# A change to a kernel

A Trainium2 kernel in raw Bass. Each change is traced through the code before it is run; then its result is given, and at the end why.

## The inputs

From the reference program:

~~~python
D_MODEL = 1024
BATCH = 1
SEQ = 256
DEPTH = 2
D_FF = 2816
FFN_RES_SCALE = 0.5
RMS_EPS = 1e-6
PLE_DIM = 256
QBLK = 128
A_HEADS = 8
A_KV_HEADS = 2
A_GROUP = A_HEADS // A_KV_HEADS
A_HEAD_DIM = 64
WINDOW = 128
B_HEADS = 8
B_Q_LORA = 256
B_KV_LORA = 128
B_NOPE_DIM = 64
B_ROPE_DIM = 32
B_V_DIM = 64
ROPE_THETA = 10000.0
C_HEADS = 16
C_HEAD_DIM = 64
FORGET_BIAS_CENTER = 3.0
N_EVEN = (DEPTH + 1) // 2
N_ODD = DEPTH // 2
EVEN_IN_SPLITS = (A_HEADS * A_HEAD_DIM, A_KV_HEADS * A_HEAD_DIM, A_KV_HEADS * A_HEAD_DIM, B_Q_LORA, B_KV_LORA, B_ROPE_DIM)
EVEN_IN_DIM = A_HEADS * A_HEAD_DIM + 2 * A_KV_HEADS * A_HEAD_DIM + B_Q_LORA + B_KV_LORA + B_ROPE_DIM
EVEN_MIX_DIM = A_HEADS * A_HEAD_DIM + B_HEADS * B_V_DIM
ODD_MIX_DIM = C_HEADS * C_HEAD_DIM
ODD_IN_DIM = 3 * ODD_MIX_DIM + C_HEADS
DEPTH_2 = 1
N_MEM = 256
EPS = 1e-6
NEG = -1e30
MOBA_HEADS = 8
MOBA_HD = 64
MOBA_WIDTH = MOBA_HEADS * MOBA_HD
MOBA_BLOCK = 256
MOBA_TOPK = 3
Q_CHUNK = 128
GMLP_GROUPS = 8
def setup_inputs(seed=0):
    out = dict(first_inputs(seed))
    for name, value in second_inputs(seed + 1).items():
        if name != "x":
            out[name + "_2"] = value
    return out
def setup_inputs(seed=0):
    import zlib
    import numpy as np
    out = dict(_drawn_inputs(seed))
    spreads = {}
    factors = {'ple_norm': 2.811,
     'ev_sinks': 3.7,
     'ev_cq_norm': 4.412,
     'ev_ckv_norm': 3.123,
     'norm_mix_g_2': 4.866,
     'gmlp_norm_g_2': 8.0,
     'norm_xa_g_2': 8.0,
     'norm_mem_g_2': 8.0,
     'norm_ffn_g_2': 30.88,
     'final_g_2': 31.968}
    for name, (base, spread) in spreads.items():
        noise = np.random.default_rng([zlib.crc32(name.encode()), seed]).standard_normal(out[name].shape)
        drawn = base * np.exp(spread * noise) if base else spread * noise
        out[name] = __import__('jax').numpy.asarray(drawn.astype(out[name].dtype))
    for name, factor in factors.items():
        out[name] = (out[name] * factor).astype(out[name].dtype)
    return out
~~~

## The kernel

This version passes the check below. Parts that the changes do not touch are left out, as marked.

~~~python
from contextlib import ExitStack
import concourse.bass as bass
from concourse import mybir
import numpy as np
F32 = mybir.dt.float32
F32R = mybir.dt.float32r
U32 = mybir.dt.uint32
BF16 = mybir.dt.bfloat16
F16 = mybir.dt.float16
ACT = mybir.ActivationFunctionType
ALU = mybir.AluOpType
AX = mybir.AxisListType.X
P = 128
T, D = 256, 1024
NT, KC = T // P, D // P
BLK, UB = 512, 4
FF, FC = 2816, 256
NFC = FF // FC
# ... lines 19 to 27 left out
HEADS_P, NKEYS, TOPK = 8, 128, 16
# ... lines 29 to 33 left out
RING = 3
# ... lines 35 to 41 left out
def stream_plan():
    ffn = NFC * 3
    plan = []
    for l in range(DEPTH):
        plan.append((f"ffa{l}", ffn))
        if l == 0:
            plan += [("ev_in", 6), ("uq", 1), ("ukv", 1), ("ev_out", units(D, D))]
        else:
            plan += [("od_in", units(D, 3 * D)), ("od_out", units(D, D))]
        plan += [(f"ffb{l}", ffn), (f"ple_proj{l}", 1), (f"ple_gate{l}", units(D, D))]
    plan += [("in2", units(D, 4608)), ("moba", units(512, D)), ("gmlp", units(512, D)),
             ("xkv", units(D, D)), ("out2", units(D, D)), ("xq", units(D, 512)), ("xo", units(512, D)),
             ("peer_q", units(D, 2048)), ("peer", NKEYS // EC * 4)]
# ... lines 55 to 92 left out
class Signal:
    def __init__(self, sem):
        self.sem, self.count, self.value, self.counted = sem, 0, {}, False
    def mark(self, *name):
        self.count += 1
        self.value[name] = self.count
        return self.sem, 1
    def also(self, *name):
        self.value[name] = self.count
# ... lines 102 to 110 left out
def build(nc, a, stop=None):
    with ExitStack() as ctx:
# ... lines 113 to 116 left out
        pe_done, act_done = Signal(sem("pe_done")), Signal(sem("act_done"))
        dve_done, pool_done = Signal(sem("dve_done")), Signal(sem("pool_done"))
        unit_loaded = [sem(f"unit_loaded{i}") for i in range(RING)]
        consts_loaded, more_consts_loaded, gains_loaded = sem("consts_loaded"), sem("more_consts_loaded"), sem("gains_loaded")
        x_loaded, x_begun = [sem(f"x_loaded{i}") for i in range(2)], sem("x_begun")
# ... lines 122 to 129 left out
        raw = sb("raw", [RING, UB, BLK])
        w_hi, w_lo = sb("w_hi", [RING, UB, BLK], F32R), sb("w_lo", [RING, UB, BLK], F32R)
        h = sb("h", [NT, D])
        x_both, a_both = sb("x_both", [KC, 2, T], F32R), sb("a_both", [EC, 2, T], F32R)
        x_hi, x_lo = x_both[:, :, 0, :], x_both[:, :, 1, :]
# ... lines 135 to 145 left out
        banks = ctx.enter_context(nc.psum_tensor("banks", [P, 8, BLK], F32))
        bank = [banks[:, b, :] for b in range(8)]
        ACC, BACK = (0, 1, 2, 3), 6
        def gu(c):
            return (0, 1) if c == 1 else (4, 5)
# ... lines 151 to 161 left out
        def gain(name, k):
            return gains[:, GAINS[name][0] + k:GAINS[name][0] + k + 1]
        def rstd(t, col=0):
            return small[:, col + 4 + t:col + 5 + t]
        def h_tile(t):
# ... lines 167 to 172 left out
        def f32(ap):
            return ap.bitcast(F32)
# ... lines 175 to 178 left out
        first, at = {}, 0
# ... lines 180 to 195 left out
        def load_unit(sp, u):
            if u - RING in plain:
                sp.wait_ge(*pe_done["used", u - RING])
            elif u >= RING:
                sp.wait_ge(*dve_done["w_lo", u - RING])
            size = P * UB * BLK
            sp.dma_start(raw[:, u % RING, :, :].rearrange("p b n -> p (b n)"),
                         a["w"][stored[u] * size:(stored[u] + 1) * size].rearrange("(p n) -> p n", p=P)).then_inc(unit_loaded[u % RING], 16)
        def split_hi(act, u):
            if u < N_UNITS and u not in plain:
                act.wait_ge(unit_loaded[u % RING], 16 * (u // RING + 1))
                if u >= RING:
                    act.wait_ge(*pe_done["used", u - RING])
                act.activation(w_hi[:, u % RING, :, :], raw[:, u % RING, :, :], ACT.Copy).then_inc(*act_done.mark("w_hi", u))
        def split_lo(e, u):
            if u < N_UNITS and u not in plain:
                e.wait_ge(*act_done["w_hi", u])
                e.tensor_tensor(w_lo[:, u % RING, :, :], raw[:, u % RING, :, :], f32(w_hi[:, u % RING, :, :]),
                                ALU.subtract).then_inc(*dve_done.mark("w_lo", u))
# ... lines 215 to 221 left out
        def split_hi_chunk(act, u, b):
            act.wait_ge(chunk_loaded[u][b], 16)
            act.activation(w_hi[:, u, b, :], raw[:, u, b, :], ACT.Copy).then_inc(*act_done.mark("w_hi", u, b))
            if b == UB - 1:
                act_done.also("w_hi", u)
        def split_lo_chunk(dve, u, b):
            dve.wait_ge(*act_done["w_hi", u, b])
            dve.tensor_tensor(w_lo[:, u, b, :], raw[:, u, b, :], f32(w_hi[:, u, b, :]),
                              ALU.subtract).then_inc(*dve_done.mark("w_lo", u, b))
            if b == UB - 1:
                dve_done.also("w_lo", u)
        def take(pe, u):
            pe.wait_ge(*act_done["w_hi", u])
            pe.wait_ge(*dve_done["w_lo", u])
            return u % RING
        def product(pe, out, s, b, width, hi, lo, start, stop):
            pe.matmul(out, hi, w_hi[:, s, b, 0:width], start=start, stop=False)
            pe.matmul(out, hi, w_lo[:, s, b, 0:width], start=False, stop=False)
            return pe.matmul(out, lo, w_hi[:, s, b, 0:width], start=False, stop=stop)
        def transpose_to(pe, out, src):
            return pe.transpose(out, src, ident[0:src.shape[0], 0:src.shape[0]])
        def wait_h(e, prev, half):
            if prev is None:
                e.wait_ge(x_loaded[half], 16)
            else:
                e.wait_ge(*dve_done["h", prev, half])
        def tensor_lift(pe, key, src, k0, chunks, b):
# ... lines 249 to 252 left out
            last.then_inc(*pe_done.mark("lift", key, k0))
        def scalar_lift(act, key, k0, chunks, b, gain_of, hi):
            act.wait_ge(*pe_done["lift", key, k0])
            for k in range(k0, min(k0 + 2, chunks)):
                act.activation(hi[:, k, :], bank[b][:, (k - k0) * T:(k - k0 + 1) * T], ACT.Copy,
                               scale=gain_of(k) if gain_of else 1.0).then_inc(*act_done.mark("lift_hi", key, k))
            act_done.also("lift_hi", key, k0)
        def vector_lift(dve, key, k0, chunks, b, gain_of, hi, lo):
            dve.wait_ge(*act_done["lift_hi", key, k0])
            for k in range(k0, min(k0 + 2, chunks)):
                part = bank[b][:, (k - k0) * T:(k - k0 + 1) * T]
                if gain_of:
                    dve.scalar_tensor_tensor(lo[:, k, :], part, gain_of(k), f32(hi[:, k, :]), ALU.mult,
                                             ALU.subtract).then_inc(*dve_done.mark("lift_lo", key, k))
                else:
                    dve.tensor_tensor(lo[:, k, :], part, f32(hi[:, k, :]),
                                      ALU.subtract).then_inc(*dve_done.mark("lift_lo", key, k))
            dve_done.also("lift_lo", key, k0)
        def wait_lift(pe, key, k):
            if k % 2 == 0:
# ... lines 273 to 336 stand in the diff
                    act.wait_ge(*act_done["square", key, t - 1])
                act.activation(junk[:, 0:width], src(t), ACT.Square,
                               accum_out=small[:, col + t:col + t + 1]).then_inc(*act_done.mark("square", key, t))
        def vector_mean(dve, key, width, col):
            dve.wait_ge(*act_done["square", key, 1])
            dve.tensor_scalar(small[:, col + 2:col + 4], small[:, col:col + 2], 1.0 / width, EPS,
# ... lines 343 to 347 left out
        def tensor_normed(pe, key, prev, part, banks=(6, 7, 2, 3)):
            wait_h(pe, prev, part)
            for i in (0, 1):
                tensor_lift(pe, key, h_chunk, 4 * part + 2 * i, KC, banks[2 * part + i])
        def scalar_normed(act, key, part, name, prev, banks=(6, 7, 2, 3), meanwhile=None):
            for i in (0, 1):
                scalar_lift(act, key, 4 * part + 2 * i, KC, banks[2 * part + i], lambda k: gain(name, k), x_hi)
            if part:
                wait_h(act, prev, 1)
                scalar_squares(act, key, h_tile, D, 0)
# ... lines 358 to 360 left out
        def vector_normed(dve, key, part, name, banks=(6, 7, 2, 3)):
            for i in (0, 1):
                vector_lift(dve, key, 4 * part + 2 * i, KC, banks[2 * part + i], lambda k: gain(name, k), x_hi, x_lo)
            if part:
                vector_mean(dve, key, D, 0)
# ... lines 366 to 368 left out
        def x_at(first=0):
            return (lambda k: x_hi[:, first + k, :]), (lambda k: x_lo[:, first + k, :])
        def a_at(first=0):
            return (lambda k: a_hi[:, first + k, :]), (lambda k: a_lo[:, first + k, :])
        def mixed_at():
            return ((lambda k: a_hi[:, k, :] if k < 4 else x_hi[:, k, :]),
                    (lambda k: a_lo[:, k, :] if k < 4 else x_lo[:, k, :]))
        def tensor_plain_unit(pe, u, operand, ks, pair, width, base, name):
            pe.wait_ge(unit_loaded[u % RING], 16 * (u // RING + 1))
            for t in range(NT):
                for k in ks:
                    last = pe.matmul(bank[pair[t]][:, 0:width], operand(k)[:, t * P:(t + 1) * P],
                                     raw[:, u % RING, base + k - ks[0], 0:width], start=k == ks[0], stop=k == ks[-1])
                last.then_inc(*pe_done.mark("block", *name, t))
            pe_done.also("used", u)
        def tensor_unit(pe, u, operand, chunks, ks, pair, width, base=0, ready=None, between=None, name=None):
            hi, lo = operand
            s = u % RING
            for t in range(NT):
                if t == 1 and between:
                    between()
                for k in ks:
                    if ready and t == 0:
                        ready(k)
                    last = product(pe, bank[pair[t]][:, 0:width], s, base + k - ks[0], width, hi(k)[:, t * P:(t + 1) * P],
                                   lo(k)[:, t * P:(t + 1) * P], k == 0, k == chunks - 1)
                last.then_inc(*pe_done.mark("unit", u, t))
                if name:
                    pe_done.also("block", *name, t)
            pe_done.also("used", u)
        def tensor_to_h(pe, stage, u0, operand, chunks, ready, hand, begun=False):
            for n in range(2):
                pair = ((6, 7) if begun else (4, 5), (0, 1))[n]
                for i, k0 in enumerate(range(0, chunks, UB)):
# ... lines 403 to 407 left out
                    take(pe, u)
                    tensor_unit(pe, u, operand, chunks, range(k0, k0 + UB), pair, BLK, ready=ready if n == 0 else None,
                                between=hand if n and chunks == UB else None,
                                name=(stage, n) if k0 + UB == chunks else None)
        def tensor_begun_rest(pe, stage, u, att, t, c):
            if t == 0 and c == 0:
                take(pe, u)
            pe.wait_ge(*dve_done["o_lo", att, UB * t + c])
            last = product(pe, bank[6 + t][:, :], u % RING, c, BLK, x_hi[:, 4 + c, t * P:(t + 1) * P],
                           x_lo[:, 4 + c, t * P:(t + 1) * P], False, c == UB - 1)
            if c == UB - 1:
                last.then_inc(*pe_done.mark("block", stage, 0, t))
                if t:
                    pe_done.also("used", u)
        def tensor_begin(pe, u, att, i):
            t, k = i // UB, i % UB
            if not i:
                take(pe, u)
            pe.wait_ge(*dve_done["o_lo", att, i])
            last = product(pe, bank[6 + t][:, :], u % RING, k, BLK, a_hi[:, k, t * P:(t + 1) * P], a_lo[:, k, t * P:(t + 1) * P],
# ... lines 428 to 430 left out
            if i == NT * UB - 1:
                pe_done.also("used", u)
# ... lines 433 to 438 left out
        def vector_to_h(dve, stage, n, begun=False):
            pair = ((6, 7) if begun else (4, 5), (0, 1))[n]
            for t in range(NT):
                dve.wait_ge(*pe_done["block", stage, n, t])
                cols = h[:, t, n * BLK:(n + 1) * BLK]
                dve.tensor_tensor(cols, bank[pair[t]][:, :], cols, ALU.add).then_inc(*dve_done.mark("h", stage, n, t))
            dve_done.also("h", stage, n)
        def ffn_up(n, c):
            return first[n] + (2 * c if c < 2 else 3 * c - 2)
# ... lines 448 to 454 stand in the diff
                if t == 1 and between:
                    between()
                for k in range(UB):
                    kk = i * UB + k
                    if ready and t == 0:
                        ready(kk)
                    last = product(pe, bank[gu(c)[t]][:, :], s, k, BLK, x_hi[:, kk, t * P:(t + 1) * P],
                                   x_lo[:, kk, t * P:(t + 1) * P], kk == 0, kk == KC - 1)
                last.then_inc(*pe_done.mark("unit", u, t))
                if i == 1:
                    pe_done.also("up", key, c, t)
            pe_done.also("used", u)
        def tensor_down_half(pe, key, c, half):
            s = ffn_down(key, c) % RING
# ... lines 469 to 474 left out
        def take_down(pe, key, c):
            take(pe, ffn_down(key, c))
# ... lines 477 to 494 left out
        def vector_back(dve, key, c, quarters):
# ... lines 496 to 498 left out
                    dve.wait_ge(*dve_done["mid", key, c, 1])
                rows = slice(q * BLOCK, (q + 1) * BLOCK)
                src = mid[rows, :, b * FC:(b + 1) * FC].rearrange("p t (f o j) -> p t f o j", f=2, j=BLOCK)
                for o in range(P // BLOCK):
                    dst = turned[o * BLOCK:(o + 1) * BLOCK, b, :, :].rearrange("p f (t o i) -> p t f o i", t=NT, i=BLOCK)
                    last = dve.transpose(dst[:, :, :, q, :], src[:, :, :, o, :])
# ... lines 505 to 513 stand in the diff
                tensor_up_half(pe, n, 1, 0, first[n] + 1)
# ... lines 515 to 522 stand in the diff
                    pe.wait_ge(*dve_done["mid", n, 0 if c == 2 else c - 1, t])
                tensor_up_half(pe, n, c, 0, ffn_up(n, c), free=free)
                tensor_up_half(pe, n, c, 1, ffn_up(n, c) + 1)
                take_down(pe, n, c - 2)
                for half in range(2):
                    tensor_down_half(pe, n, c - 2, half)
                pe_done.also("used", ffn_down(n, c - 2))
            tensor_back(pe, n, NFC - 1)
            for half in range(2):
                for c in (NFC - 2, NFC - 1):
# ... lines 533 to 535 left out
                    if half == 1:
                        pe_done.also("used", ffn_down(n, c))
                    if half == 1 and c == NFC - 2:
                        hand()
        def scalar_ffn(act, n, prev, hand):
            def silu(c):
                for t in range(NT):
                    act.wait_ge(*pe_done["up", n, c, t])
                    act.activation(gated[:, 2 * (c % 2) + t, :], bank[gu(c)[t]][:, 0:FC], ACT.Silu,
                                   scale=rstd(t)).then_inc(*act_done.mark("silu", n, c, t))
            def hi(c):
                b = c % 2
                act.wait_ge(*(pe_done if turned_by_tensor(c) else dve_done)["back", n, c])
                if c >= 2:
                    act.wait_ge(*pe_done["down", n, c - 2, 1])
                act.activation(a_hi[:, 2 * b:2 * b + 2, :], back_at(c),
                               ACT.Copy).then_inc(*act_done.mark("a_hi", n, c))
# ... lines 553 to 560 stand in the diff
            if n not in CROSSED:
                silu(0)
            for c in range(1, NFC):
                split_hi(act, ffn_up(n, c) + LEAD)
                if n in CROSSED and c == 1:
                    silu(0)
                split_hi(act, ffn_up(n, c) + 1 + LEAD)
# ... lines 568 to 575 left out
        def vector_ffn(dve, n, prev, hand):
            def both(c):
                for t in range(NT):
                    dve.wait_ge(*act_done["silu", n, c, t])
                    dve.scalar_tensor_tensor(mid[:, t, c % 2 * FC:(c % 2 + 1) * FC], bank[gu(c)[t]][:, FC:2 * FC], rstd(t),
                                             gated[:, 2 * (c % 2) + t, :], ALU.mult,
                                             ALU.mult).then_inc(*dve_done.mark("mid", n, c, t))
            def lo(c):
                b = c % 2
                dve.wait_ge(*act_done["a_hi", n, c])
                dve.tensor_tensor(a_lo[:, 2 * b:2 * b + 2, :], back_at(c), f32(a_hi[:, 2 * b:2 * b + 2, :]),
                                  ALU.subtract).then_inc(*dve_done.mark("a_lo", n, c))
# ... lines 588 to 595 stand in the diff
            if n not in CROSSED:
                both(0)
            for c in range(1, NFC):
                if n not in CROSSED or c > 1:
                    vector_back(dve, n, c - 1, (0, 1))
                split_lo(dve, ffn_up(n, c) + LEAD)
# ... lines 602 to 616 left out
        def vector_acc_to_h(dve, stage, key, c, scale, half):
# ... lines 618 to 622 left out
            dve_done.also("h", stage, half)
        ple_in, ple_gate = view(14848, 2, T), view(15360, NT, D)
        PLE_BANKS, PROJ_BANKS, GATE_BANKS = (6, 7, 1, 3), ((4, 5), (0, 2)), ((6, 7), (1, 3))
        def tensor_ple(pe, l, prev, hand):
            key, g0, p0 = f"ple{l}", first[f"ple_gate{l}"], first[f"ple_proj{l}"]
            take(pe, p0)
# ... lines 629 to 634 left out
            for n in range(2):
                for i in range(2):
# ... lines 637 to 639 left out
                    take(pe, u)
                    tensor_unit(pe, u, x_at(), KC, range(4 * i, 4 * i + 4), GATE_BANKS[n], BLK,
                                ready=(lambda k: wait_lift(pe, key, k)) if n == 0 else None, name=(key, n) if i else None)
        def scalar_ple_start(act, l, prev):
            act.wait_ge(p_loaded, 16 * (l + 1))
            act.wait_ge(*pe_done["used", ffn_down(f"ffb{l}", NFC - 2)])
            act.activation(a_hi[:, 2:4, :], ple_in, ACT.Copy).then_inc(*act_done.mark("ple_a_hi", l))
# ... lines 647 to 663 left out
        def vector_ple_start(dve, l):
            dve.wait_ge(*act_done["ple_a_hi", l])
            dve.tensor_tensor(a_lo[:, 2:4, :], ple_in, f32(a_hi[:, 2:4, :]),
                              ALU.subtract).then_inc(*dve_done.mark("ple_a_lo", l))
            vector_normed(dve, f"ple{l}", 0, f"ple{l}", PLE_BANKS)
        def vector_ple(dve, l, hand):
            key, g0, p0 = f"ple{l}", first[f"ple_gate{l}"], first[f"ple_proj{l}"]
            def adds(n):
# ... lines 672 to 680 left out
                dve_done.also("h", key, n)
# ... lines 682 to 702 left out
        def turned_out(e, by, key, i, places, b, scale):
            e.wait_ge(*pe_done["turn", key, i])
            for r0, r1, c0, c1, place in places:
                if by == 0:
                    last = e.activation(place, bank[b][r0:r1, c0:c1], ACT.Copy, scale=scale)
# ... lines 708 to 718 left out
        def scale_out(e, t, psum, place, col=0):
            if t == 0:
                return e.activation(place, psum, ACT.Copy, scale=rstd(t, col))
# ... lines 722 to 732 left out
        class Attention:
# ... lines 734 to 812 left out
            def scalar_out(self, act, r):
                act.wait_ge(*pe_done["values", self.key, r])
                for hi, lo, psum in self.outs(r):
                    last = act.activation(hi, psum, ACT.Copy)
                last.then_inc(*act_done.mark("o_hi", self.key, r))
            def scalar_weights(self, act, r):
                m = 2 * len(self.keys(self.steps[r][0]))
                act.wait_ge(*pe_done["weights", self.key, r])
                act.activation(ext[:, r % 2, 0:m * P], bank[2 + r % 2][:, 0:m * P],
                               ACT.Copy).then_inc(*act_done.mark("weights", self.key, r))
# ... lines 823 to 833 left out
            def vector_step(self, dve, s):
# ... lines 835 to 866 left out
                if self.at(s) and sink is not None:
                    dve.wait_ge(*dve_done["low", key, s])
                    dve.tensor_tensor(self.col(3, s), self.col(1, s), sink[:, h0:h0 + 2],
                                      ALU.subtract).then_inc(*dve_done.mark("gap", key, s))
# ... lines 871 to 879 left out
            def vector_out(self, dve, r):
                dve.wait_ge(*act_done["o_hi", self.key, r])
                for hi, lo, psum in self.outs(r):
                    last = dve.tensor_tensor(lo, psum, f32(hi), ALU.subtract)
# ... lines 884 to 897 left out
        def rotate(dve, key, x1, x2, cos, sin, t1, t2):
# ... lines 899 to 905 left out
            dve.tensor_tensor(x1, x1, t2, ALU.subtract).then_inc(*dve_done.mark("rot5", key))
# ... lines 907 to 937 left out
        def tensor_even(pe, prev, hand):
            e0, uq, ukv, o0 = first["ev_in"], first["uq"], first["ukv"], first["ev_out"]
            for at, n in enumerate((2, 1, 0)):
                pair, width = PIN_BANKS[n], EV_WIDTHS[n]
                for i in range(2):
# ... lines 943 to 952 left out
                    take(pe, u)
                    tensor_unit(pe, u, x_at(), KC, range(4 * i, 4 * i + 4), pair, width,
                                ready=(lambda k: wait_lift(pe, "mix0", k)) if n == 2 else None,
                                between=(lambda: tensor_normed(pe, "mix0", prev, 1)) if n == 2 and i == 0 else None,
                                name=("ev", n) if i else None)
            pe.wait_ge(*act_done["lift_hi", "cq", 0])
# ... lines 959 to 964 left out
            pe.wait_ge(*act_done["lift_hi", "ckv", 0])
# ... lines 966 to 1027 left out
        def scalar_even(act, prev, hand):
# ... lines 1029 to 1033 left out
            act.activation(ident_bf, ident, ACT.Copy)
            act.activation(causal_bf, const("causal")[:, P:T], ACT.Copy)
            act.wait_ge(alibi_loaded, 16)
            act.activation(one_j.bitcast(BF16), one_i, ACT.Copy).then_inc(*act_done.mark("masks"))
# ... lines 1038 to 1047 left out
            scalar_lift(act, "cq", 0, 2, 0, lambda k: gain("cq", k), latents)
            scalar_lift(act, "ckv", 0, 1, 1, lambda k: gain("ckv", k), latents[:, 2:3, :])
# ... lines 1050 to 1117 left out
        def pool_even(pool):
            pool.wait_ge(*dve_done["mid", "ffa0", 3, 1])
# ... lines 1120 to 1153 left out
        def tensor_odd(pe, prev, hand):
            o0 = first["od_in"]
            def unit(i):
                n, k0, u = i // 2, 4 * (i % 2), o0 + crossed(i)
                take(pe, u)
# ... lines 1159 to 1161 left out
                tensor_unit(pe, u, x_at(), KC, range(k0, k0 + 4), PAIRS_C[n], BLK,
                            ready=(lambda k: wait_lift(pe, "mix1", k)) if n == 0 else None,
# ... lines 1164 to 1170 left out
            for k in range(KC):
                last = pe.matmul(bank[0][0:2 * HEADS_C, 0:T], f_both[:, k, :, :].rearrange("p s h -> p (s h)"), x_hi[:, k, :],
                                 start=k == 0, stop=k == KC - 1)
                if k < KC - 1:
                    pe.matmul(bank[0][0:HEADS_C, 0:T], f_hi[:, k, :], x_lo[:, k, :], start=False, stop=False)
                if k == KC - 2:
                    pe.matmul(bank[0][0:HEADS_C, 0:T], f_hi[:, KC - 1, :], x_lo[:, KC - 1, :], start=False, stop=False)
# ... lines 1178 to 1233 left out
        def scalar_odd(act, prev, hand):
            o0 = first["od_in"]
            act.wait_ge(wf_loaded, 16)
            act.activation(f_hi[:, :, :], f_raw, ACT.Copy).then_inc(*act_done.mark("f_hi"))
# ... lines 1238 to 1269 left out
        def vector_odd(dve, hand):
            o0 = first["od_in"]
            dve.wait_ge(*act_done["f_hi"])
            dve.tensor_tensor(f_lo[:, :, :], f_raw, f32(f_hi[:, :, :]), ALU.subtract).then_inc(*dve_done.mark("f_lo"))
# ... lines 1274 to 1294 left out
            dve.tensor_tensor(lf, z, lf, ALU.subtract).then_inc(*dve_done.mark("forget", "logf"))
# ... lines 1296 to 1365 left out
        def tensor_moba_lift(pe, prev, part):
            wait_h(pe, prev, part)
# ... lines 1368 to 1383 left out
        def tensor_moba(pe, prev, hand):
            m0, mo, gm, kv, o2 = (first[n] for n in ("in2", "moba", "gmlp", "xkv", "out2"))
            def unit(i):
# ... lines 1387 to 1392 left out
                tensor_unit(pe, u, x_at(), KC, range(k0, k0 + 4), PAIRS_M[n], BLK,
                            ready=(lambda k: wait_lift(pe, "mix2", k)) if n == 0 else None,
# ... lines 1395 to 1440 left out
            def memory_half(n, u, meanwhile=None):
                for i in range(2):
                    take(pe, u + i)
                    tensor_unit(pe, u + i, x_at(), KC, range(4 * i, 4 * i + 4), ((4, 5), (0, 1))[n], BLK,
                                ready=(lambda k: wait_lift(pe, "mem", k)) if n == 0 else None, name=("mem", n) if i else None)
# ... lines 1446 to 1449 left out
            for n in range(2):
# ... lines 1451 to 1454 left out
                tensor_unit(pe, kv + n, a_at(), 4, range(4), MB_BANKS[n], BLK,
                            ready=(lambda k: wait_lift(pe, "uz", k)) if n == 0 else None, name=("mb", n))
            def lift_gates(part):
                pe.wait_ge(*dve_done["weighed", "mb", part])
# ... lines 1459 to 1462 left out
            for n in range(2):
                for i in range(2):
# ... lines 1465 to 1473 left out
                    tensor_unit(pe, u, x_at(), KC, range(4 * i, 4 * i + 4), ((4, 5), (0, 1))[n], BLK,
                                ready=(lambda k: wait_lift(pe, "gates", k)) if n == 0 else None,
# ... lines 1476 to 1678 left out
        def tensor_cross(pe, prev, hand):
# ... lines 1680 to 1687 left out
            def out_part(t, ks):
                for k in ks:
                    last = product(pe, bank[6 + t][:, :], xo % RING, k, BLK, a_hi[:, k, t * P:(t + 1) * P],
                                   a_lo[:, k, t * P:(t + 1) * P], k == 0, k == UB - 1)
                return last
            take(pe, q0)
# ... lines 1694 to 1698 left out
            take(pe, q0 + 1)
            queries(1, 0, range(4, 8)).then_inc(*pe_done.mark("block", "xq", 0, 0))
            queries(0, 1, range(2, 4)).then_inc(*pe_done.mark("used", q0))
# ... lines 1702 to 1707 left out
            pe_done.also("used", q0 + 1)
# ... lines 1709 to 1717 left out
            take(pe, xo)
# ... lines 1719 to 1729 left out
            pe_done.also("used", xo)
# ... lines 1731 to 1734 left out
        def scalar_cross(act, prev, hand):
# ... lines 1736 to 1746 left out
            act.activation(place, psum, ACT.Copy, scale=DX ** -0.5).then_inc(*act_done.mark("turned", "qx", 1))
# ... lines 1748 to 1820 left out
        second_hi = (x_hi[:, EC:KC, :], x_hi[:, 0:EC, :], a_hi[:, :, :])
        second_lo = (x_lo[:, EC:KC, :], x_lo[:, 0:EC, :], a_lo[:, :, :])
        scaled_h = shaped(one_i, NT, D)
        wide_hi, wide_lo = (x_hi[:, 0:EC, :], a_hi[:, :, :]), (x_lo[:, 0:EC, :], a_lo[:, :, :])
# ... lines 1825 to 1844 left out
        def tensor_scores(pe, n):
            pe.wait_ge(*act_done["turned", ("peer", n), 2])
            pe.wait_ge(keys_loaded, 16)
            for t in range(NT):
                if n:
                    pe.wait_ge(*act_done["scores", n - 1, t])
                if n in (1, 2):
                    pe.wait_ge(*dve_done["lift_lo", ("scaled", 2 - n), 2])
# ... lines 1853 to 1859 left out
        def scalar_scores(act, n):
            for t in range(NT):
                act.wait_ge(*pe_done["scores", n, t])
                l0 = t * 16 + PER * n
                act.activation(scores[:, l0:l0 + PER, :], bank[2 + t][:, :].rearrange("p (a b) -> p a b", a=PER),
                               ACT.Copy).then_inc(*act_done.mark("scores", n, t))
# ... lines 1866 to 1902 left out
        def vector_ranks(dve):
            dve.wait_ge(*dve_done["found", ("pairs", N_BLK - 1), True])
            dve.tensor_tensor(buf["expv"], value, value[:, :, 0:1].broadcast_to([P, n_pairs, TOPK]),
                              ALU.subtract).then_inc(*dve_done.mark("routed", "less"))
# ... lines 1907 to 1940 left out
        def vector_gather(dve, side, to):
# ... lines 1942 to 1948 left out
            dve_done.also("routed", to)
        def vector_rest(dve):
            dve.wait_ge(*act_done["routed", "weight"])
            dve.scalar_tensor_tensor(routed[:, 3, :], bank[0][:, 0:T], ROUTE_SCALE, routed[:, 2, :], ALU.mult,
                                     ALU.subtract).then_inc(*dve_done.mark("rest"))
        def scalar_by_rank(act, side):
            act.wait_ge(*dve_done["routed", "where"])
            act.activation(by_rank[side], keys_of[:, :, side, :].unsqueeze(3).broadcast_to([P, n_pairs, TOPK, TOPK]),
                           ACT.Copy).then_inc(*act_done.mark("routed", "ranked", side))
# ... lines 1958 to 1993 left out
        def scalar_table(act, o):
# ... lines 1995 to 1997 left out
            for i in range(2):
                act.activation(oct_table[:, o % N_STAGES, :, 4 * i:4 * i + 4, :].rearrange("p q t j -> p t q j"),
                               bank[((0, 1), (2, 3))[o % 2][i]][:, :].rearrange("p (t q j) -> p t q j", t=4, q=N_PIECES),
                               ACT.Copy, scale=1.0 / ROUTE_SCALE).then_inc(*act_done.mark("table", o))
# ... lines 2002 to 2018 left out
        def scalar_scaled(act):
            for t in range(NT):
                act.activation(scaled_h[:, t, :], h_tile(t), ACT.Copy, scale=rstd(t)).then_inc(*act_done.mark("scaled_h"))
# ... lines 2022 to 2028 left out
        def scalar_scaled_lift(act, half):
            for i in range(2):
                scalar_lift(act, ("scaled", half), 2 * i, EC, 2 + i, lambda k: gain("ffn", EC * half + k), wide_hi[half])
        def vector_scaled_lift(dve, half):
            for i in range(2):
                vector_lift(dve, ("scaled", half), 2 * i, EC, 2 + i, lambda k: gain("ffn", EC * half + k), wide_hi[half],
                            wide_lo[half])
        def tensor_experts(pe, c, half):
            n = N_BLK + c
            u = q0 + up_slot(c) + half
            s = take(pe, u)
            if c == 0:
                for part in range(2):
                    pe.wait_ge(*act_done["lift_hi", ("scaled", part), 2])
                    pe.wait_ge(*dve_done["lift_lo", ("scaled", part), 2])
# ... lines 2044 to 2048 left out
            for f in range(2):
                out = bank[PAIRS_P[half][f]]
                for k in range(KC):
                    both, hi = wide_both[k // EC][:, k % EC, :, :].rearrange("p s t -> p (s t)"), wide_hi[k // EC][:, k % EC, :]
                    at = k % 2 * 2 * P + f * P
                    if k:
                        pe.matmul(out[:, 0:T], w_lo[:, s, k // 2, at:at + P], hi, start=False, stop=False)
                    last = pe.matmul(out[:, :], w_hi[:, s, k // 2, at:at + P], both, start=k == 0, stop=k == KC - 1)
                    if not k:
                        pe.matmul(out[:, 0:T], w_lo[:, s, k // 2, at:at + P], hi, start=False, stop=False)
            last.then_inc(*pe_done.mark("block", "wide", n, half))
            pe_done.also("used", u)
        def evacuate(act, n):
            for t in range(NT):
                act.wait_ge(*pe_done["block", "wide", n, t])
                act.activation(qn[:, t, n * BLK:(n + 1) * BLK], bank[PAIRS_P[n % 2][t]][:, :], ACT.Copy,
# ... lines 2065 to 2067 left out
        def wide_part(half, part):
            b = PAIRS_P[half][0]
            return banks[:, b:b + 2, part * T:(part + 1) * T]
        def scalar_low(act, c, half):
# ... lines 2072 to 2074 left out
            act.activation(wide_stage(c, half), wide_part(half, 1), ACT.Copy).then_inc(*act_done.mark("low_out", c, half))
# ... lines 2076 to 2103 left out
        def scalar_second(act, c):
            if c >= 3:
                act.wait_ge(*pe_done["used", q0 + down_slot(c - 3) + 1])
            for b in range(2):
                act.wait_ge(*dve_done["weighed", c, b])
                act.activation(second_hi[c % 3][:, 2 * b:2 * b + 2, :], gated[:, 2 * b:2 * b + 2, :],
                               ACT.Copy).then_inc(*act_done.mark("second_hi_part", c, b))
            act_done.also("second_hi", c)
        def vector_second(dve, c):
            for b in range(2):
                dve.wait_ge(*act_done["second_hi_part", c, b])
                dve.tensor_tensor(second_lo[c % 3][:, 2 * b:2 * b + 2, :], gated[:, 2 * b:2 * b + 2, :],
                                  f32(second_hi[c % 3][:, 2 * b:2 * b + 2, :]),
                                  ALU.subtract).then_inc(*dve_done.mark("second_lo", c))
        def tensor_last(pe):
            c, u = N_CHUNKS - 1, q0 + down_slot(N_CHUNKS - 1)
            take(pe, u)
            pe.wait_ge(*act_done["second_hi", c])
            pe.wait_ge(*dve_done["second_lo", c])
            take(pe, u + 1)
            for t in range(NT):
                for half in range(2):
                    for f in range(EC):
                        last = product(pe, bank[2 * t + half][:, :], (u + f // 2) % RING, 2 * (f % 2) + half, BLK,
# ... lines 2128 to 2130 left out
        def tensor_second(pe, c, i):
            u = q0 + down_slot(c) + i
            s = take(pe, u)
# ... lines 2134 to 2146 left out
            pe_done.also("used", u)
        def tensor_peer(pe, prev):
            for s in range(N_SLOTS):
# ... lines 2150 to 2158 left out
                else:
                    take(pe, q0 + s)
                    if n >= 2 and not k0:
                        pe.wait_ge(*act_done["evacuated", n - 2, 1])
                    tensor_unit(pe, q0 + s, x_at(), KC, range(k0, k0 + UB), PAIRS_P[n % 2], BLK,
                                ready=(lambda k: wait_lift(pe, "ffn", k)) if n == 0 else None,
# ... lines 2165 to 2176 left out
        def scalar_peer(act, prev):
            for s in range(N_SLOTS):
# ... lines 2179 to 2200 left out
                if s == 32:
                    act.wait_ge(*pe_done["routed", "expv"])
                    act.activation(routed[:, 2, :], bank[0][:, 0:T], ACT.Copy, scale=ROUTE_SCALE).then_inc(*act_done.mark("routed", "weight"))
                if s == 37:
                    act.wait_ge(*pe_done["routed", "col_i"])
                    act.activation(routed[:, 0:2, :].rearrange("p a b -> p (a b)"), bank[1][:, :],
                                   ACT.Copy).then_inc(*act_done.mark("routed", "at"))
# ... lines 2208 to 2257 left out
        def sync_peer(sp):
            for s in range(N_SLOTS):
                if q0 + s + LEAD + RING < N_UNITS:
                    load_unit(sp, q0 + s + LEAD + RING)
# ... lines 2262 to 2269 left out
        final_row = one_i[:, 0:D]
        def out_cols(half):
            return slice(half * BLK, (half + 1) * BLK)
        def scalar_out(act):
            for t in range(NT):
                for half in range(2):
# ... lines 2276 to 2280 left out
                    act_done.also("last_square", t, half)
            act.wait_ge(*pool_done["last_rstd", 1])
            act.wait_ge(*dve_done["last_gained"])
            act.activation(h[:, 1, out_cols(0)], last_gained, ACT.Copy,
                           scale=small[:, 33:34]).then_inc(*act_done.mark("out", 1, 0))
        def vector_out(dve):
            for t in range(NT):
# ... lines 2288 to 2297 left out
                dve.tensor_scalar(small[:, 28 + t:29 + t], small[:, 24 + 2 * t:25 + 2 * t], 1.0 / D, EPS, ALU.mult,
# ... lines 2299 to 2301 left out
                dve.scalar_tensor_tensor(small[:, 30 + t:31 + t], small[:, 25 + 2 * t:26 + 2 * t], 1.0 / D, small[:, 28 + t:29 + t],
# ... lines 2303 to 2314 left out
        def sync_out(sp):
            for t, c0, c1, made in ((0, 0, D, dve_done["out", 0, 1]), (1, 0, BLK, act_done["out", 1, 0]),
                                    (1, BLK, D, dve_done["out", 1, 1])):
                sp.wait_ge(*made)
                sp.dma_start(a["out"][t * P:(t + 1) * P, c0:c1], h[:, t, c0:c1]).then_inc(out_stored, 16)
            sp.wait_ge(out_stored, 48)
        def tensor_program(pe):
# ... lines 2322 to 2328 stand in the diff
            pe.wait_ge(more_consts_loaded, 16)
            tensor_even(pe, "ffa0", lambda: tensor_normed(pe, "ffb0", "mix0", 0))
            tensor_ffn(pe, "ffb0", "mix0", lambda: tensor_normed(pe, "ple0", "ffb0", 0, PLE_BANKS))
            tensor_ple(pe, 0, "ffb0", lambda: tensor_normed(pe, "ffa1", "ple0", 0))
            tensor_ffn(pe, "ffa1", "ple0", lambda: tensor_normed(pe, "mix1", "ffa1", 0, MIX1_BANKS))
            tensor_odd(pe, "ffa1", lambda: tensor_normed(pe, "ffb1", "mix1", 0))
# ... lines 2335 to 2339 left out
        def scalar_program(act):
            act.wait_ge(gains_loaded, 16)
            act.activation(small[:, 80:81], gains[:, 0:1], ACT.Copy)
            scalar_first(act)
            scalar_ffn(act, "ffa0", None, lambda: scalar_normed(act, "mix0", 0, "mix0", "ffa0"))
            scalar_even(act, "ffa0", lambda: scalar_normed(act, "ffb0", 0, "ffb0", "mix0"))
# ... lines 2346 to 2355 left out
        def vector_program(dve):
            dve.wait_ge(gains_loaded, 16)
            vector_first(dve)
            vector_ffn(dve, "ffa0", None, lambda: vector_normed(dve, "mix0", 0, "mix0"))
# ... lines 2360 to 2371 left out
        def pool_program(pool):
            pool.wait_ge(consts_loaded, 16)
            pool_root(pool, "ffa0", 0)
# ... lines 2375 to 2389 left out
        def sync_program(sp):
            sp.dma_start(consts[:, 0:n_soon], a["consts"][:, 0:n_soon]).then_inc(consts_loaded, 16)
            sp.dma_start(gains[:, :], a["gains"]).then_inc(gains_loaded, 16)
            def load_x(c0, c1, loaded):
                sp.dma_start(h[:, :, c0:c1], a["x"][:, c0:c1].rearrange("(t p) d -> p t d", p=P)).then_inc(loaded, 16)
            load_x(0, T, x_begun)
            load_by_chunks(sp, 0, lambda: load_x(T, BLK, x_loaded[0]))
            load_x(BLK, D, x_loaded[1])
            load_by_chunks(sp, 1)
            load_by_chunks(sp, 2)
            for u in range(3, q0 + LEAD + RING):
# ... lines 2401 to 2427 left out
def pack_pipeline(up, down, c_up, c_down):
    if c_up == c_down:
        up = up.reshape(-1, 2, P, UB, 2, BLK // 2).transpose(0, 4, 2, 1, 3, 5).reshape(-1, P, UB, BLK)
        return np.concatenate([up, down])
    parts = [up[:2 * c_up]]
    n = len(up) // c_up
    for c in range(2, n):
        parts += [up[c * c_up:(c + 1) * c_up], down[(c - 2) * c_down:(c - 1) * c_down]]
    return np.concatenate(parts + [down[(n - 2) * c_down:]])
def pack_ffn(gate_up, down):
    gu = gate_up.reshape(D, 2, NFC, FC).transpose(0, 2, 1, 3).reshape(D, 2 * FF)
    dn = down.reshape(FF // P, P, 2, BLK).transpose(0, 2, 1, 3).reshape(-1, UB, P, BLK).transpose(0, 2, 1, 3)
    return pack_pipeline(pack(gu), dn, 2, 1)
def lay_out(x):
# ... lines 2442 to 2444 left out
    for l in range(DEPTH):
        stream.append(pack_ffn(x["ffa_w_gate_up"][l], x["ffa_w_down"][l]))
        if l == 0:
            w_in = x["ev_w_in"][0]
            n_q = HEADS_A * DA
            q = w_in[:, :n_q].reshape(D, KV_A, HEADS_A // KV_A, DA).transpose(0, 2, 1, 3).reshape(D, n_q)
            stream += [pack(np.concatenate([q, w_in[:, n_q:]], 1)), pack(x["ev_w_uq"][0], 384),
                       pack(x["ev_w_ukv"][0]), pack(x["ev_w_out"][0])]
        else:
            w_in = x["od_w_in"][0][:, :3 * D].reshape(D, 3, 2, BLK)
            stream += [pack(w_in.transpose(0, 2, 1, 3).reshape(D, 3 * D)), pack(x["od_w_out"][0])]
# ... lines 2456 to 2458 left out
    down = x["peer_w_down_2"][0].reshape(NKEYS, NKEYS, D).transpose(2, 1, 0).reshape(D, NKEYS * NKEYS)
    up = x["peer_w_up_2"][0].reshape(NKEYS, NKEYS, 2, BLK).transpose(1, 2, 0, 3)
    up = up.reshape(-1, UB, P, BLK).transpose(0, 2, 1, 3)
    stream.append(pack_pipeline(pack(down), up, 2, 2))
# ... lines 2463 to 2471 left out
    return {
        "w": np.concatenate(stream).reshape(-1), "x": x["x"][0], "gains": gains, "consts": consts, "alibi": alibi,
        "p0": rows(x["p"][0, 0].T), "p1": rows(x["p"][1, 0].T), "sinks": x["ev_sinks"][0],
        "w_f": rows(x["od_w_in"][0][:, 3 * D:]), "b_f": x["od_b_f"][0], "final_norm": x["final_norm"],
# ... lines 2476 to 2479 left out
def kernel(stop=None, **inputs):
# ... lines 2481 to 2485 left out
    a["out"] = nc.dram_tensor("out", (T, D), F32, kind="ExternalOutput").ap()
    build(nc, a, stop)
    got = run_bass_kernel_spmd(nc, [{f"in_{n}": v for n, v in arrays.items()}], core_ids=[0])
    return got.results[0]["out"].reshape(1, T, D)
~~~

## The check

Each version is built for the chip and then run in the instruction-level simulator with its race detector on. The run must end, and the outputs must be finite and agree with the reference within bounds. A version can fail by a data race, a semaphore race, a deadlock, NaN or inf, wrong values, a read of memory that it has not written, or a refusal by the build. The simulator fills memory that was never written with NaN and refuses most reads of bytes that still belong to an earlier tile. The race detector takes semaphore waits and drains, with what follows from them, as order. Queue order serves between TensorE's matmuls and transposes, except in the row-tile case below; on another engine it does not order a compute instruction's write after an earlier compute instruction's read, whatever the distance. It also counts as data races, when nothing orders them, two engines on one PSUM bank and 32-partition quadrant, reads included; two matmuls from different row tiles of one tiling mode into one bank and quadrant; and two Pool instructions in which different Q7 cores both read or both write the same 16 partitions, the cores being counted from each operand's start partition. A wait on an engine's compute instruction covers its earlier compute instructions. Most reads of SBUF or PSUM bytes last written under another tensor's name are refused, padding included.

## Change 1, to the kernel above

~~~diff
--- before.py
+++ after.py
@@ -273,64 +273,57 @@
                 pe.wait_ge(*act_done["lift_hi", key, k])
                 pe.wait_ge(*dve_done["lift_lo", key, k])
         def first_lift(k):
-            return bank[(6, 7, 0, 1)[k]][:, 0:T]
-        def tensor_first(pe, part):
-            pe.wait_ge((x_begun, x_loaded[0])[part], 16)
-            for k in (2 * part, 2 * part + 1):
+            return bank[(6, 7, 0, 1, 2, 3, 6, 7)[k]][:, 0:T]
+        def tensor_first(pe, ks, loaded):
+            pe.wait_ge(loaded, 16)
+            for k in ks:
                 for t in range(NT):
                     last = transpose_to(pe, first_lift(k)[:, t * P:(t + 1) * P], h_chunk(t, k))
                 last.then_inc(*pe_done.mark("lift", "ffa0", k))
-        def tensor_first_unit(pe):
-            for k in range(UB):
-                if k == 2:
-                    tensor_first(pe, 1)
+        def tensor_first_units(pe):
+            for k in range(KC):
+                if k == 1:
+                    tensor_first(pe, (2, 3), x_loaded[0])
+                if k == 3:
+                    tensor_first(pe, range(4, KC), x_loaded[1])
+                u, b = k // UB, k % UB
                 pe.wait_ge(*act_done["lift_hi", "ffa0", k])
-                pe.wait_ge(*act_done["w_hi", 0, k])
+                pe.wait_ge(*act_done["w_hi", u, b])
                 for t in range(NT):
-                    pe.matmul(bank[gu(0)[t]][:, :], x_hi[:, k, t * P:(t + 1) * P], w_hi[:, 0, k, :], start=k == 0, stop=False)
+                    pe.matmul(bank[gu(0)[t]][:, :], x_hi[:, k, t * P:(t + 1) * P], w_hi[:, u, b, :], start=k == 0, stop=False)
                 pe.wait_ge(*dve_done["lift_lo", "ffa0", k])
                 for t in range(NT):
-                    pe.matmul(bank[gu(0)[t]][:, :], x_lo[:, k, t * P:(t + 1) * P], w_hi[:, 0, k, :], start=False, stop=False)
-                pe.wait_ge(*dve_done["w_lo", 0, k])
+                    pe.matmul(bank[gu(0)[t]][:, :], x_lo[:, k, t * P:(t + 1) * P], w_hi[:, u, b, :], start=False, stop=False)
+                pe.wait_ge(*dve_done["w_lo", u, b])
                 for t in range(NT):
-                    last = pe.matmul(bank[gu(0)[t]][:, :], x_hi[:, k, t * P:(t + 1) * P], w_lo[:, 0, k, :], start=False, stop=False)
-            last.then_inc(*pe_done.mark("used", 0))
-            tensor_normed(pe, "ffa0", None, 1)
+                    last = pe.matmul(bank[gu(0)[t]][:, :], x_hi[:, k, t * P:(t + 1) * P], w_lo[:, u, b, :], start=False,
+                                     stop=k == KC - 1)
+                    if k == KC - 1:
+                        last.then_inc(*pe_done.mark("up", "ffa0", 0, t))
+                if k == UB - 1:
+                    last.then_inc(*pe_done.mark("used", 0))
+            pe_done.also("used", 1)
         def scalar_first(act):
-            for k in range(UB):
+            for k in range(KC):
                 act.wait_ge(*pe_done["lift", "ffa0", k])
                 act.activation(x_hi[:, k, :], first_lift(k), ACT.Copy,
                                scale=gain("ffa0", k)).then_inc(*act_done.mark("lift_hi", "ffa0", k))
-                split_hi_chunk(act, 0, k)
+                split_hi_chunk(act, k // UB, k % UB)
+            for b in range(UB):
+                split_hi_chunk(act, 2, b)
+            scalar_squares(act, "ffa0", h_tile, D, 0)
         def vector_first(dve):
-            for k in range(UB):
+            for k in range(KC):
                 dve.wait_ge(*act_done["lift_hi", "ffa0", k])
                 dve.scalar_tensor_tensor(x_lo[:, k, :], first_lift(k), gain("ffa0", k), f32(x_hi[:, k, :]), ALU.mult,
                                          ALU.subtract).then_inc(*dve_done.mark("lift_lo", "ffa0", k))
-                split_lo_chunk(dve, 0, k)
-        def scalar_first_rest(act):
-            wait_h(act, None, 1)
-            for k in (4, 6):
-                scalar_lift(act, "ffa0", k, KC, k // 2, lambda k: gain("ffa0", k), x_hi)
-                for b in (k - 4, k - 3):
-                    split_hi_chunk(act, 1, b)
-            for b in range(UB):
-                split_hi_chunk(act, 2, b)
-            scalar_squares(act, "ffa0", h_tile, D, 0)
-        def vector_first_rest(dve):
-            for k in (4, 6):
-                vector_lift(dve, "ffa0", k, KC, k // 2, lambda k: gain("ffa0", k), x_hi, x_lo)
-                for b in (k - 4, k - 3):
-                    split_lo_chunk(dve, 1, b)
+                split_lo_chunk(dve, k // UB, k % UB)
             for b in range(UB):
                 split_lo_chunk(dve, 2, b)
             vector_mean(dve, "ffa0", D, 0)
-        def wait_first(pe, k):
-            if k % 2 == 0:
-                pe.wait_ge(*act_done["lift_hi", "ffa0", k])
-                pe.wait_ge(*dve_done["lift_lo", "ffa0", k])
-            pe.wait_ge(*act_done["w_hi", k // UB, k % UB])
-            pe.wait_ge(*dve_done["w_lo", k // UB, k % UB])
+        def wait_chunk(pe, u, b):
+            pe.wait_ge(*act_done["w_hi", u, b])
+            pe.wait_ge(*dve_done["w_lo", u, b])
         def scalar_squares(act, key, src, width, col):
             for t in range(NT):
                 if t:
@@ -448,7 +441,7 @@
         def ffn_down(n, c):
             return first[n] + (3 * c + 6 if c < NFC - 2 else 2 * NFC + c)
         def tensor_up_half(pe, key, c, i, u, between=None, ready=None, free=None):
-            s = u if u < 2 else take(pe, u)
+            s = u if u < RING else take(pe, u)
             for t in range(NT):
                 if free:
                     free(t)
@@ -505,9 +498,9 @@
             last.then_inc(*dve_done.mark("back", key, c))
         def tensor_ffn(pe, n, prev, hand):
             def ready(k):
-                (wait_first(pe, k) if n == "ffa0" else wait_lift(pe, n, k))
+                wait_lift(pe, n, k)
             if n == "ffa0":
-                tensor_first_unit(pe)
+                tensor_first_units(pe)
             else:
                 tensor_up_half(pe, n, 0, 0, first[n], lambda: tensor_normed(pe, n, prev, 1), ready)
             if n in CROSSED:
@@ -515,8 +508,9 @@
                 tensor_up_half(pe, n, 0, 1, first[n] + 2, None, ready)
                 tensor_up_half(pe, n, 1, 1, first[n] + 3)
             else:
-                tensor_up_half(pe, n, 0, 1, first[n] + 1, None, ready)
-                tensor_up_half(pe, n, 1, 0, first[n] + 2)
+                if n != "ffa0":
+                    tensor_up_half(pe, n, 0, 1, first[n] + 1, None, ready)
+                tensor_up_half(pe, n, 1, 0, first[n] + 2, None, (lambda k: wait_chunk(pe, 2, k)) if n == "ffa0" else None)
                 tensor_up_half(pe, n, 1, 1, first[n] + 3)
             for c in range(2, NFC):
                 def free(t, c=c):
@@ -553,8 +547,6 @@
             if n != "ffa0":
                 split_hi(act, ffn_up(n, 0) + LEAD)
                 scalar_normed(act, n, 1, n, prev)
-            else:
-                scalar_first_rest(act)
             split_hi(act, first[n] + 1 + LEAD)
             if n == "ffa0":
                 act.wait_ge(*pool_done["rstd", n])
@@ -588,8 +580,6 @@
             if n != "ffa0":
                 split_lo(dve, ffn_up(n, 0) + LEAD)
                 vector_normed(dve, n, 1, n)
-            else:
-                vector_first_rest(dve)
             split_lo(dve, first[n] + 1 + LEAD)
             if n == "ffa0":
                 dve.wait_ge(*pool_done["rstd", n])
@@ -2322,7 +2312,7 @@
             pe.wait_ge(consts_loaded, 16)
             for _ in range(WARM):
                 transpose_to(pe, bank[5][:, 0:P], ident)
-            tensor_first(pe, 0)
+            tensor_first(pe, (0, 1), x_begun)
             for _ in range(WARM // 2):
                 transpose_to(pe, bank[5][:, 0:P], ident)
             tensor_ffn(pe, "ffa0", None, lambda: tensor_normed(pe, "mix0", "ffa0", 0))
~~~

### Trace

1. The hunks in order.
- `first_lift` covers k = 0..7 with banks (6, 7, 0, 1, 2, 3, 6, 7), columns 0:T.
- `tensor_first` takes a chunk list and a load semaphore.
- `tensor_first_units` runs all 8 chunks over units 0 and 1 into `bank[gu(0)[t]]` (banks 4, 5). Lifts (2, 3) are issued at k = 1, lifts 4..7 at k = 3. It marks "up", "used" 0 and "used" 1. The call `tensor_normed(pe, "ffa0", None, 1)` goes.
- `scalar_first` and `vector_first` loop over 8 chunks and absorb the unit 2 splits, the squares and the mean. The `_rest` functions go.
- `wait_first` becomes `wait_chunk(pe, u, b)`.
- `tensor_up_half` skips `take` for `u < RING` (now also u = 2).
- `tensor_ffn` drops the second up half for "ffa0" and gives unit `first[n] + 2` a `wait_chunk`.
- `scalar_ffn` and `vector_ffn` lose the `_rest` calls.
- `tensor_program` calls `tensor_first(pe, (0, 1), x_begun)`.

2. Bank map of the lifts. Each lift is 2 transposes of [128, 128] fp32 into columns 0:128 and 128:256 of one bank.
- k = 0, 1: banks 6, 7, issued in `tensor_program`.
- k = 2, 3: banks 0, 1, issued at the top of trip k = 1.
- k = 4, 5, 6, 7: banks 2, 3, 6, 7, issued at the top of trip k = 3.
Banks 6 and 7 are each written twice. Banks 4, 5 hold the accumulation and are touched by no lift. The warm-up transposes into bank 5 precede the `start=k == 0` matmul on the TensorE queue, which the check takes as order.

3. Is the second write to bank 6 (lift 6) ordered after the readers of lift 0? The readers are `act.activation(x_hi[:, k, :], first_lift(k), ...)` marked "lift_hi" 0 and `dve.scalar_tensor_tensor(x_lo[:, k, :], first_lift(k), ...)` marked "lift_lo" 0. In trip k = 0 TensorE runs `pe.wait_ge(*act_done["lift_hi", "ffa0", k])` and `pe.wait_ge(*dve_done["lift_lo", "ffa0", k])`. Lift 6 is issued in trip 3, behind both waits. Bank 7: readers marked "lift_hi" 1 and "lift_lo" 1 are waited on in trip 1, also ahead of trip 3. Both reuses are closed by those two lines.

4. ScalarE against VectorE on one bank. For each k VectorE starts with `dve.wait_ge(*act_done["lift_hi", "ffa0", k])`, so its read follows ScalarE's. ScalarE's read of bank 6 for k = 6 waits on `pe_done["lift", "ffa0", 6]`, which follows TensorE's wait on "lift_lo" 0, so it is after VectorE's read of lift 0. The same chain holds for k = 7 with "lift_lo" 1. ScalarE's wait is on the mark of the last transpose of that k, which covers the first.

5. Input coverage. `load_x(0, T, x_begun)` brings columns 0:256 (chunks 0, 1), `load_x(T, BLK, x_loaded[0])` columns 256:512 (chunks 2, 3), `load_x(BLK, D, x_loaded[1])` columns 512:1024 (chunks 4..7). `tensor_first` waits to 16 on the matching semaphore for each group. `h_chunk` is in left-out lines.

6. Removed waits. `scalar_first_rest` began with `wait_h(act, None, 1)`, that is `x_loaded[1]` ≥ 16, which guarded `scalar_squares` reading all 1024 columns of `h`. Is the read now unordered? ScalarE waits on `pe_done["lift", "ffa0", k]` for k = 0..7. Lift 0 follows `x_begun`, lift 2 follows `x_loaded[0]`, lift 4 follows `x_loaded[1]`. The detector counts what follows from a wait, so all three loads precede the squares. The `wait_h` in the removed `tensor_normed` is replaced by `pe.wait_ge(loaded, 16)`.

7. Deadlock trace.
- ScalarE order: hi 0, w_hi(0,0), hi 1, w_hi(0,1), ..., hi 7, w_hi(1,3), w_hi(2,0..3), squares.
- VectorE order: lo k, w_lo(u,b) in the same sequence; each waits only on a ScalarE mark of the same trip.
- TensorE trip 0 needs hi 0, lo 0, w_hi(0,0), w_lo(0,0); lift 0 is already issued.
- Trip 1 issues lifts 2, 3 (needs only a DMA), then needs hi 1; lift 1 is issued.
- Trip 3 issues lifts 4..7, then needs hi 3; lift 3 came in trip 1.
- Trip 7 needs hi 7, w_hi(1,3), w_lo(1,3), all reachable.
The sync queue issues the x loads and units 0, 1, 2 before the `load_unit` loop; the body of `load_by_chunks` is left out. `chunk_loaded[u][b]` is used for u = 0, 1, 2 and b = 0..3 as before the change. In these trips no wait needs, through its producer's own earlier waits, an instruction behind the waiter, so no cycle forms.

8. Accumulation. With u, b = k // 4, k % 4, chunk k meets slot u, block b; the removed second half used s = 1 and block k with kk = 4 + k, the same pairing. Each k issues hi·w_hi, lo·w_hi, hi·w_lo, the three terms of `product`. `start` is set once per bank (t = 0 bank 4, t = 1 bank 5) at k = 0, and `stop` on the last matmul per bank at k = 7. The Trainium skill, "PSUM — Partial Sum Buffer", states that a first matmul clears the written bits of its own bank only, so the transposes into banks 0..3, 6, 7 leave the sums in 4, 5 intact.

9. Marks. At k = 3, `last` (t = 1) gets one `then_inc` for "used" 0; at k = 7 each t gets one for "up"; no instruction gets two. `pe_done.also("used", 1)` takes the count of "up" t = 1, the last reader of slot 1. `silu(0)` waits on "up" 0, t, which exists. `split_hi(act, first[n] + 1 + LEAD)` waits on "used" u − 3, earlier on TensorE than any `take` of that unit; `LEAD` is left out. Removed names are "unit" (1, t) and the paired lift marks; no printed line waits on "unit".

10. Unit 2. `stream_plan` puts "ffa0" first, so only it owns u < 3. `tensor_up_half(pe, n, 1, 0, first[n] + 2, ...)` sets s = 2 and calls `ready(kk)` with kk = 0..3 at t = 0, giving `wait_chunk(pe, 2, 0..3)`; t = 1 is behind those waits. This is the else branch; `CROSSED` is left out, and the printed `if n != "ffa0"` test and the `if n == "ffa0"` of the `wait_chunk` argument sit in that branch.

11. Later use of the lift banks. Chunk c = 1 writes `gu(1)` = banks 0, 1, last read by lifts 2, 3; TensorE waited on hi and lo of 2 and 3 in those trips. Banks 2, 3, 6, 7 are next written after trip 7, by which TensorE has waited on hi 4..7 and lo 4..7. Later ScalarE and VectorE access to those banks follows TensorE marks issued after that. The engines, operand shapes and dtypes equal those of k = 0..3, and no SBUF is added.

12. Weighing. No printed line yields a race, cycle, unwritten read or wrong pairing. The riskiest new access is the rewrite of banks 6, 7 by lifts 6, 7 in trip 3, closed by `pe.wait_ge(*dve_done["lift_lo", "ffa0", k])` and the "lift_hi" wait in trips 0 and 1. Next is the squares' read of `h`, closed through `pe_done["lift", "ffa0", 4]`. The version is expected to pass.

Verdict before the run: it passes the check (chance of passing: 88 in 100).

### Result

The version passed the check. It also gave the right result on a Trainium2 chip.

## Why change 1 passed

A near version failed with a data race:

~~~text
PsumBankConflict: PSUM bank conflict (core 0): DVE READ(banks) and the earlier Activation READ(banks) both use PSUM bank 2, partitions 0-31, and nothing orders them: the earlier instruction is Activation instruction #12 and engine DVE is only synchronized with Activation instructions through #10.
Prior Instruction I-11749 : ACT Activation wait:S[pe_done]>=5 out=[dt.float32r@x_both_set+2560:[[4096, 128], [1, 256]]] in=[dt.float32@banks_set+1280:[[4096, 128], [1, 256]], 0, dt.float32@gains_sb_set+5:[[115, 128], [1, 1]], 0] func=ActivationFunctionType.Copy  update:S[act_done]++1
[cut]
~~~

From that version to this one (the hunks that bear on the fault; one other is left out):

~~~diff
--- before.py
+++ after.py
@@ -274,8 +274,8 @@
                 pe.wait_ge(*dve_done["lift_lo", key, k])
         def first_lift(k):
-            return bank[(6, 7, 0, 1)[k]][:, 0:T]
-        def tensor_first(pe, part):
-            pe.wait_ge((x_begun, x_loaded[0])[part], 16)
-            for k in (2 * part, 2 * part + 1):
+            return bank[(6, 7, 0, 1, 2, 3, 6, 7)[k]][:, 0:T]
+        def tensor_first(pe, ks, loaded):
+            pe.wait_ge(loaded, 16)
+            for k in ks:
                 for t in range(NT):
                     last = transpose_to(pe, first_lift(k)[:, t * P:(t + 1) * P], h_chunk(t, k))
@@ -284,7 +284,7 @@
             for k in range(KC):
                 if k == 1:
-                    tensor_first(pe, 1)
+                    tensor_first(pe, (2, 3), x_loaded[0])
                 if k == 3:
-                    tensor_normed(pe, "ffa0", None, 1)
+                    tensor_first(pe, range(4, KC), x_loaded[1])
                 u, b = k // UB, k % UB
                 pe.wait_ge(*act_done["lift_hi", "ffa0", k])
@@ -304,12 +304,8 @@
                     last.then_inc(*pe_done.mark("used", 0))
             pe_done.also("used", 1)
-        def first_chunk(k):
-            if k < UB:
-                return first_lift(k)
-            return bank[2 + (k - UB) // 2][:, k % 2 * T:(k % 2 + 1) * T]
         def scalar_first(act):
             for k in range(KC):
-                act.wait_ge(*pe_done["lift", "ffa0", k if k < UB else k // 2 * 2])
-                act.activation(x_hi[:, k, :], first_chunk(k), ACT.Copy,
+                act.wait_ge(*pe_done["lift", "ffa0", k])
+                act.activation(x_hi[:, k, :], first_lift(k), ACT.Copy,
                                scale=gain("ffa0", k)).then_inc(*act_done.mark("lift_hi", "ffa0", k))
                 split_hi_chunk(act, k // UB, k % UB)
@@ -320,5 +316,5 @@
             for k in range(KC):
                 dve.wait_ge(*act_done["lift_hi", "ffa0", k])
-                dve.scalar_tensor_tensor(x_lo[:, k, :], first_chunk(k), gain("ffa0", k), f32(x_hi[:, k, :]), ALU.mult,
+                dve.scalar_tensor_tensor(x_lo[:, k, :], first_lift(k), gain("ffa0", k), f32(x_hi[:, k, :]), ALU.mult,
                                          ALU.subtract).then_inc(*dve_done.mark("lift_lo", "ffa0", k))
                 split_lo_chunk(dve, k // UB, k % UB)
~~~

The change is most exposed in the PSUM banks that hold the lifted chunks. The deciding rule is in the Trainium skill, "PSUM — Partial Sum Buffer": two engines on one bank and quadrant at once collide, read against read and at disjoint columns too. The message agrees.

The near version's `first_chunk(k)` put chunks 4 and 5 in bank 2, at columns 0:256 and 256:512. The message names ScalarE's read at `banks_set+1280`, which is 2 × 512 + 256, writing `x_both_set+2560`, which is 5 × 512: chunk 5. VectorE's line is cut; it is likely the read of chunk 4, whose `dve.wait_ge(*act_done["lift_hi", "ffa0", k])` reaches ScalarE instruction #10, while chunk 5's read is #12. The original paired lift was safe because `act_done.also("lift_hi", key, k0)` pointed VectorE's wait behind both ScalarE reads of the bank.

Here `return bank[(6, 7, 0, 1, 2, 3, 6, 7)[k]][:, 0:T]` puts one chunk in a bank at a time, so the per-chunk wait orders both readers. Banks 6 and 7 are rewritten in trip 3, after TensorE waited on "lift_hi" and "lift_lo" of chunks 0 and 1 in trips 0 and 1.

The trace in hindsight. The forecast was right. Steps 2 to 4 decided it: the one-chunk-per-bank map, the reuse of banks 6 and 7 closed by TensorE's waits in trips 0 and 1, and VectorE's wait on "lift_hi" k. Step 4 did not spell out VectorE's chunk k against ScalarE's chunk k + 1, the pair that likely broke the near version; step 2's map closes it. Steps 5, 7, 9 and 10 rested on left-out lines (`h_chunk`, `load_by_chunks`, `LEAD`, `CROSSED`), and step 10 inferred the else branch. The pass settles those: no deadlock, race or wrong pairing was reported, and the chip run gave the right result.

To carry over. When a change makes ScalarE and VectorE hand over PSUM chunks one at a time, map each chunk to its bank and check that VectorE's read of chunk k shares no bank and quadrant with ScalarE's unordered read of chunk k + 1. For a reused bank, find the TensorE waits that cover both earlier readers ahead of the rewrite.
